# A change to a kernel

A Trainium2 kernel in raw Bass. Each change is traced through the code before it is run; then its result is given, and at the end why.

## The inputs

From the reference program:

~~~python
D_MODEL = 2048
BATCH = 1
SEQ = 256
DEPTH = 1
MIX_WIDTH = D_MODEL
POOL_WIDTH = MIX_WIDTH // 2
POOL_WINDOWS = (2, 4, 8, 16)
POOL_GROUP = POOL_WIDTH // len(POOL_WINDOWS)
FOX_WIDTH = MIX_WIDTH - POOL_WIDTH
FOX_HEADS = 8
FOX_HEAD_DIM = FOX_WIDTH // FOX_HEADS
Q_BLOCK = 128
IN_COLS = POOL_WIDTH + 3 * FOX_WIDTH + FOX_HEADS
N_MEM = 256
XATTN_HEADS = 4
XATTN_HEAD_DIM = D_MODEL // XATTN_HEADS
PEER_HEADS = 8
PEER_KEYS = 128
PEER_EXPERTS = PEER_KEYS * PEER_KEYS
PEER_QUERY_DIM = 256
PEER_HALF = PEER_QUERY_DIM // 2
PEER_TOPK = 16
PEER_TOKEN_CHUNK = 128
EPS = 1e-6
kernel_name = "hymba_pool_fox_peer_layer"
_drawn_inputs = setup_inputs
def setup_inputs(seed: int = 0) -> dict:
    key = jax.random.key(seed)
    ks = jax.random.split(key, 24)
    n = jax.random.normal
    D = D_MODEL
    f32 = jnp.float32
    return {
        "x": n(ks[0], (BATCH, SEQ, D), f32),
        "mem": n(ks[1], (BATCH, N_MEM, D), f32),
        "mix_norm": 1.0 + 0.05 * n(ks[2], (DEPTH, D), f32),
        "w_in": n(ks[3], (DEPTH, D, IN_COLS), f32) * D ** -0.5,
        "b_forget": 3.0 + 0.1 * n(ks[4], (DEPTH, FOX_HEADS), f32),
        "pool_w": n(ks[5], (DEPTH, len(POOL_WINDOWS), POOL_GROUP, POOL_GROUP), f32) * POOL_GROUP ** -0.5,
        "pool_scale": 1.0 + 0.1 * n(ks[6], (DEPTH, POOL_WIDTH), f32),
        "w_out": n(ks[7], (DEPTH, MIX_WIDTH, D), f32) * MIX_WIDTH ** -0.5,
        "xattn_norm": 1.0 + 0.05 * n(ks[8], (DEPTH, D), f32),
        "mem_norm": 1.0 + 0.05 * n(ks[9], (DEPTH, D), f32),
        "xattn_wq": n(ks[10], (DEPTH, D, D), f32) * D ** -0.5,
        "xattn_wk": n(ks[11], (DEPTH, D, D), f32) * D ** -0.5,
        "xattn_wv": n(ks[12], (DEPTH, D, D), f32) * D ** -0.5,
        "xattn_wo": n(ks[13], (DEPTH, D, D), f32) * D ** -0.5,
        "peer_norm": 1.0 + 0.05 * n(ks[14], (DEPTH, D), f32),
        "peer_wq": n(ks[15], (DEPTH, D, PEER_HEADS * PEER_QUERY_DIM), f32) * D ** -0.5,
        "peer_sub_keys": n(ks[16], (DEPTH, PEER_HEADS, 2, PEER_KEYS, PEER_HALF), f32) * PEER_HALF ** -0.5,
        "peer_u": n(ks[17], (DEPTH, PEER_EXPERTS, D), f32) * D ** -0.5,
        "peer_v": n(ks[18], (DEPTH, PEER_EXPERTS, D), f32) * 0.3,
        "final_norm": 1.0 + 0.05 * n(ks[19], (D,), f32),
    }
def setup_inputs(seed=0):
    import zlib
    import numpy as np
    out = dict(_drawn_inputs(seed))
    spreads = {}
    factors = {'b_forget': 24.424, 'xattn_norm': 5.683, 'mem_norm': 4.429, 'peer_norm': 6.705}
    for name, (base, spread) in spreads.items():
        noise = np.random.default_rng([zlib.crc32(name.encode()), seed]).standard_normal(out[name].shape)
        drawn = base * np.exp(spread * noise) if base else spread * noise
        out[name] = __import__('jax').numpy.asarray(drawn.astype(out[name].dtype))
    for name, factor in factors.items():
        out[name] = (out[name] * factor).astype(out[name].dtype)
    return out
~~~

## The kernel

This version passes the check below. Parts that the changes do not touch are left out, as marked.

~~~python
import concourse.bass as bass
from concourse import mybir
from contextlib import ExitStack
class Steps:
    def __init__(self, engine, semaphore, passed=None):
        self.engine, self.semaphore, self.passed, self.n = engine, semaphore, passed, 0
    def __call__(self, instruction, apart=False):
        instruction.then_inc(self.semaphore, 1)
        self.n, self.steps = self.n + 1, self.steps + 1
        self.engine.wait_ge(self.semaphore, self.n)
        if apart:
            self.engine.sem_inc(self.passed, 1)
# ... lines 13 to 23 left out
):
    F32, F32R, BF16, U32 = mybir.dt.float32, mybir.dt.float32r, mybir.dt.bfloat16, mybir.dt.uint32
    ALU, ACT, AX = mybir.AluOpType, mybir.ActivationFunctionType, mybir.AxisListType
    P = 128
    S, D = x.shape[1], x.shape[2]
    TT = S // P
    KT = D // P
    PW = pool_scale.shape[1]
    FH = b_forget.shape[1]
    FD = (D - PW) // FH
    WINDOWS = (2, 4, 8, 16)
    GT = PW // len(WINDOWS) // P
# ... lines 36 to 38 left out
    PH = peer_sub_keys.shape[1]
    KEYS = peer_sub_keys.shape[3]
    TOP = 16
    EPS = 1e-6
    LOW, MASKED = -3.0e38, -1.0e30
    assert TT == 2 and FD == P and XT == 4 and KEYS == P and S == mem.shape[1]
    CW, KC = 512, 2
    CH = KT // KC
    RING = 4
    HALF = CH // 2
    CT = CW // P
    assert HALF == RING
    ITEMS = {}
    at = 0
    for name, cols in (("in", PW + 3 * (D - PW)), ("k", D), ("v", D), ("out", D), ("q", D), ("o", D), ("peer", D)):
        ITEMS[name] = (at, cols // CW)
        at += cols // CW
    LAST = at - 1
    T_IN = (PW + 2 * (D - PW)) // CW
    GROUPS = TT * PH
# ... lines 59 to 61 left out
    KB = 1024
# ... lines 63 to 75 left out
    t2_hi, t2_lo = put("t2_hi", [P, KT, S], F32R, at_t2), put("t2_lo", [P, KT, S], F32R, at_t2 + 16 * KB)
    raw = put("raw", [P, RING, KC, CW], F32, at_raw)
    w_hi = put("w_hi", [P, RING, KC, CW], F32R, at_split)
    w_lo = put("w_lo", [P, RING, KC, CW], F32R, at_split + 16 * KB)
# ... lines 80 to 92 left out
    hn = put("hn", [P, TT, D], F32, at_k)
    foxT = put("foxT", [P, PW // P + 2 * FH, S], F32, at_v)
    memv = put("memv", [P, TT, D], F32, at_v)
    peer_gain = put("peer_gain", [P, D], F32, at_v)
    scores = put("scores", [P, TT, PH * 2 * KEYS], F32, at_v)
# ... lines 98 to 104 left out
    hs = put("hs", [P, 2, TT, CW], F32, at_f)
# ... lines 106 to 109 left out
    pq = put("pq", [P, 2, CT, S], F32, at_f)
# ... lines 111 to 123 left out
    G_MIX, G_MEM, G_X, G_PEER, G_POOL = 0, KT, 2 * KT, 3 * KT, 4 * KT
# ... lines 125 to 129 left out
    rstd = put("rstd", [P, TT], F32)
# ... lines 131 to 159 left out
    dots = put("dots", [P, 2, TOP], F32)
    acts = put("acts", [P, 2, TOP], F32)
# ... lines 162 to 165 left out
    w_q_r, w_o_r, w_peer_r = rows(xattn_wq), rows(xattn_wo), rows(peer_wq)
    u_rows, v_rows = peer_u.rearrange("o n d -> (o n) d"), peer_v.rearrange("o n d -> (o n) d")
    with ExitStack() as ctx:
        acc = ctx.enter_context(nc.psum_tensor("acc", [P, 2, 2, CW], F32))
        misc = ctx.enter_context(nc.psum_tensor("misc", [P, 4, CW], F32))
        def sem(name):
            return ctx.enter_context(nc.semaphore(name))
        mem_landed, small_landed, pool_landed = sem("mem_landed"), sem("small_landed"), sem("pool_landed")
        sk_landed, pgain_landed, fgain_landed, out_landed = sem("sk_landed"), sem("pgain_landed"), sem("fgain_landed"), sem("out_landed")
# ... lines 175 to 181 stand in the diff
        tr_ready, tr_hi, tr_lo = sem("tr_ready"), sem("tr_hi"), sem("tr_lo")
        f_done, fa_ready, fl_ready, cum_ready = sem("f_done"), sem("fa_ready"), sem("fl_ready"), sem("cum_ready")
        diff_ready, poolT_done = sem("diff_ready"), sem("poolT_done")
        qk_done, qk_read, fneg_ready, fexp_done, fp_ready = sem("qk_done"), sem("qk_read"), sem("fneg_ready"), sem("fexp_done"), sem("fp_ready")
        pT_done, pT_copied, fo_done, fo_hi, fo_lo = sem("pT_done"), sem("pT_copied"), sem("fo_done"), sem("fo_hi"), sem("fo_lo")
        h_copied = sem("h_copied")
        xs_done, xneg_ready, xexp_done, xp_ready = sem("xs_done"), sem("xneg_ready"), sem("xexp_done"), sem("xp_ready")
        xpT_done, xpT_copied, xo_done, xo_hi, xo_lo = sem("xpT_done"), sem("xpT_copied"), sem("xo_done"), sem("xo_hi"), sem("xo_lo")
        skT_done, skT_copied, ps_done, scores_ready = sem("skT_done"), sem("skT_copied"), sem("ps_done"), sem("scores_ready")
        u_landed = [sem(f"u_landed{s}") for s in range(4)]
        v_landed = [sem(f"v_landed{s}") for s in range(4)]
        routed, idx_v_ready, nbest_ready, gexp_done = sem("routed"), sem("idx_v_ready"), sem("nbest_ready"), sem("gexp_done")
        dot_done, gelu_done, wts_ready, diag_ready, v_used = sem("dot_done"), sem("gelu_done"), sem("wts_ready"), sem("diag_ready"), sem("v_used")
        y_gained, y_rstd = sem("y_gained"), sem("y_rstd")
        y_done, y_added, y_squared, y_var, y_root, y_ready = sem("y_done"), sem("y_added"), sem("y_squared"), sem("y_var"), sem("y_root"), sem("y_ready")
        dve_step, act_step, pool_step, passed = sem("dve_step"), sem("act_step"), sem("pool_step"), sem("passed")
        x_squared, table_ready, zero_ready, v_added, y_scaled = sem("x_squared"), sem("table_ready"), sem("zero_ready"), sem("v_added"), sem("y_scaled")
        block = ctx.enter_context(nc.Block())
# ... lines 200 to 205 stand in the diff
        PAIR0 = {"x": 0, "mem": PAIRS, "h1": 2 * PAIRS, "h2": 3 * PAIRS}
        BY_DVE = [k for k in range(TOP) if k % 3 == 2]
        BY_PE = [k for k in range(TOP) if k % 3 != 2]
        E0 = ITEMS["peer"][0]
# ... lines 210 to 212 left out
        def _(sp):
# ... lines 214 to 233 left out
            for name, w in (("k", w_k_r), ("v", w_v_r), ("out", w_out_r), ("q", w_q_r)):
                n0, items = ITEMS[name]
                with sp.Fori(0, items) as i:
                    item(i + n0, w, i)
            n0, items = ITEMS["o"]
            item(n0, w_o_r, 0, chunks=range(HALF))
            sp.wait_ge(xpT_done, XH)
            sp.dma_start(skraw[:, :, :], peer_sub_keys[0].rearrange("h c k d -> k (h c) d")).then_inc(sk_landed, 16)
            item(n0, w_o_r, 0, chunks=range(HALF, CH))
            sp.wait_ge(xo_done, 2 * XH)
            sp.dma_start(peer_gain[:, :], peer_norm[0:1, :].to_broadcast([P, D])).then_inc(pgain_landed, 16)
# ... lines 245 to 253 stand in the diff
                    sp.wait_ge((y_scaled, y_ready)[half], c + 1)
                    cols = slice(half * D // 2, (half + 1) * D // 2)
                    sp.dma_start(out[0, c * P:(c + 1) * P, cols], y_out[:, c, cols]).then_inc(out_landed, 16)
            sp.wait_ge(out_landed, 16 * 2 * TT)
        @block.gpsimd
        def _(pool):
# ... lines 260 to 263 left out
            def low_parts(n, half):
                for j in range(half * HALF, half * HALF + HALF, 2):
                    pool.wait_ge(hi_done, n * CH + (j + 1))
                    nc.gpsimd.tensor_tensor(w_lo[:, j % RING, :, :], raw[:, j % RING, :, :],
                                            w_hi[:, j % RING, :, :].bitcast(F32), ALU.subtract).then_inc(lo_even, 1)
# ... lines 269 to 287 left out
            def gather_u(p, q, k, fresh=False):
                if not (fresh and k < 4):
                    wait_apart(pool, dot_done, p * TOP + (k - 3))
                nc.gpsimd.indirect_dma_start(
                    out=u_ring[:, k % 4, :], out_offset=None, in_=u_rows,
                    in_offset=bass.IndirectOffsetOnAxis(ap=idx_u[:, q, k:k + 1], axis=0)).then_inc(u_landed[k % 4], 16)
            def gather_v(g, q, k, fresh=False):
                if not (fresh and k < 4):
                    wait_apart(pool, v_used, g * TOP + (k - 3))
# ... lines 297 to 308 stand in the diff
            pool.wait_ge(routed, 1)
            for part, ks in EARLY:
                if part is not None:
# ... lines 312 to 319 stand in the diff
            pool.wait_ge(idx_v_ready, GROUPS)
            for k in range(TOP):
                if k - 4 in BY_DVE:
                    pool.wait_ge(v_added, BY_DVE.index(k - 4) + 1)
                elif k >= 4:
                    pool.wait_ge(v_used, (GROUPS - 1) * TOP + BY_PE.index(k - 4) + 1)
                else:
                    pool.wait_ge(v_used, (GROUPS - 1) * TOP + k - 3)
# ... lines 328 to 331 left out
        def _(act):
            def high_parts(n, half, first=False, chunks=None):
                for j in chunks or range(half * HALF, half * HALF + HALF):
                    act.wait_ge(raw_landed[j % RING], n * (2 * 16) + 16 * (j // RING + 1))
                    if not first:
                        act.wait_ge(chunk_used, n * CH + (j - RING + 1))
                    nc.scalar.activation(w_hi[:, j % RING, :, :], raw[:, j % RING, :, :], ACT.Copy).then_inc(hi_done, 1)
# ... lines 339 to 386 left out
            for g in range(len(WINDOWS)):
                act.wait_ge(poolT_done, g + 1)
                for dt in range(GT):
                    col = G_POOL + g * GT + dt
                    ins = nc.scalar.activation(t1_hi[:, g * GT + dt, :], misc[:, g, dt * S:(dt + 1) * S], ACT.Copy,
                                               scale=gains[:, col:col + 1])
                ins.then_inc(tr_hi, 1)
            for p in range(PAIRS):
                act.wait_ge(tr_ready, PAIR0["mem"] + p + 1)
                for kk in range(2):
# ... lines 397 to 413 stand in the diff
                    for f in range(FH):
                        act.wait_ge(fo_done, f + 1)
                        nc.scalar.activation(t1_hi[:, PW // P + f, :], misc[:, 2 + f % 2, 0:S], ACT.Copy).then_inc(fo_hi, 1)
# ... lines 417 to 419 left out
            def residual_items(name, hi, gain, pair0, squares0):
                n0, items = ITEMS[name]
# ... lines 422 to 437 left out
            for i in range(items):
# ... lines 439 to 444 left out
                high_parts(n0 + i + 1, 0)
            x_exps(XH - 1)
            for u in range(2 * XH):
                act.wait_ge(xo_done, u + 1)
                nc.scalar.activation(t1_hi[:, 2 * u:2 * u + 2, :], xo_bank(u).rearrange("p (a s) -> p a s", a=2),
# ... lines 450 to 458 stand in the diff
                nc.scalar.activation(exps[:, :], best[:, :], ACT.Exp, bias=neg_best[:, 0:1],
                                     accum_out=exp_sum[:, 0:1]).then_inc(gexp_done, 1)
            def diagonals(g, q, fresh=False):
                act.wait_ge(wts_ready, g + 1)
                for k in range(TOP):
# ... lines 464 to 478 stand in the diff
                    if c or i >= 2:
                        act.wait_ge(y_squared, 4 * c + i - 1)
                    nc.scalar.activation(junk[:, i % 2, :], y_sum[:, c, i * CW:(i + 1) * CW], ACT.Square,
# ... lines 482 to 485 left out
                nc.scalar.activation(y_out[:, c, 0:D // 2], y_out[:, c, 0:D // 2], ACT.Copy, scale=rstd[:, c:c + 1]).then_inc(y_scaled, 1)
            gate_exp(0)
            for i in range(1, items):
# ... lines 489 to 502 stand in the diff
                act.wait_ge(v_used, (GROUPS - 1) * TOP + m - 3)
                nc.scalar.activation(diag[:, m % 4, :], ident[:, :], ACT.Copy, scale=wts[:, 1, k:k + 1]).then_inc(diag_ready, 1)
            finish(1)
        @block.vector
        def _(dve):
            step = Steps(dve, dve_step, passed=passed)
            def low_parts(n, half, chunks=None):
                for j in chunks or range(half * HALF + 1, half * HALF + HALF, 2):
                    dve.wait_ge(hi_done, n * CH + (j + 1))
                    nc.vector.tensor_tensor(w_lo[:, j % RING, :, :], raw[:, j % RING, :, :],
                                            w_hi[:, j % RING, :, :].bitcast(F32), ALU.subtract).then_inc(lo_odd, 1)
            def reciprocal_root(k, sums):
# ... lines 515 to 519 left out
                nc.vector.reciprocal(rstd[:, :], rt[:, :]).then_inc(rstd_ready, 1)
                dve.wait_ge(rstd_ready, k)
            def pair_lo(done, count, bank, hi, lo, kt, gain):
                dve.wait_ge(done, count)
                for kk in range(2):
                    ins = nc.vector.scalar_tensor_tensor(
                        lo[:, bass.ds(kt + kk, 1), :], misc[:, bank:bank + 1, kk * S:(kk + 1) * S],
                        gains[:, bass.ds(kt + (gain + kk), 1)], hi[:, bass.ds(kt + kk, 1), :].bitcast(F32),
# ... lines 528 to 539 stand in the diff
            nc.vector.memset(warm[:, :], 0.0).then_inc(zero_ready, 1)
            nc.vector.memset(wf_hi[:, :, :].bitcast(F32), 0.0).then_inc(zero_ready, 1)
            nc.vector.memset(wf_lo[:, :, :].bitcast(F32), 0.0).then_inc(zero_ready, 1)
            dve.wait_ge(x_landed[1], 16)
            step(nc.vector.tensor_tensor_reduce(out=normed[:, 1, :], in0=h[:, 1, :], in1=h[:, 1, :], scale=1.0, scalar=0.0,
# ... lines 545 to 557 left out
            nc.vector.tensor_tensor(wf_lo[:, :, 0:FH], wf[:, :, :], wf_hi[:, :, 0:FH].bitcast(F32), ALU.subtract).then_inc(wf_ready, 1)
            dve.wait_ge(inv_ready, 1)
            step(nc.vector.reciprocal(inv[:, :, :], inv[:, :, :]))
            with dve.Fori(0, T_IN // 2) as b:
# ... lines 562 to 569 stand in the diff
            dve.wait_ge(fa_ready, 1)
            step(nc.vector.tensor_scalar(fz[:, :], fz[:, :], 0.0, None, ALU.min))
# ... lines 572 to 587 left out
            window_diff(3)
            window_diff(2)
# ... lines 590 to 597 stand in the diff
            step(nc.vector.tensor_tensor_scan(fa[:, :], fones[:, :], fz[:, :], 0.0, ALU.mult, ALU.add))
            step(nc.vector.tensor_scalar(cum[:, :], fa[:, :], -1.0 / FSCALE, None, ALU.mult))
            step(nc.vector.tensor_copy(cum_hi[:, :], cum[:, :]))
            nc.vector.tensor_tensor(cum_lo[:, :], cum[:, :], cum_hi[:, :].bitcast(F32), ALU.subtract).then_inc(cum_ready, 1)
            nc.vector.tensor_copy(sel_r[:, :, :], sel[:, :, :]).then_inc(cum_ready, 1)
# ... lines 603 to 610 stand in the diff
                    u = f * TT + t
                    dve.wait_ge(qk_done, u + 1)
                    nc.vector.tensor_tensor_reduce(
                        out=foxs[:, f, t * P:(2 * t + 1) * P], in0=misc[:, u % 4, 0:(t + 1) * P], in1=mask[:, (1 - t) * P:2 * P],
                        scale=1.0, scalar=LOW, op0=ALU.add, op1=ALU.max, accum_out=fmax[:, f, t:t + 1]).then_inc(qk_read, 1)
            dve.wait_ge(qk_read, FH * TT)
            nc.vector.tensor_scalar(fneg[:, :, :], fmax[:, :, :], -FSCALE, None, ALU.mult).then_inc(fneg_ready, 1)
            for g in range(len(WINDOWS)):
                dve.wait_ge(tr_hi, PAIRS + g + 1)
                for dt in range(GT):
                    col = G_POOL + g * GT + dt
                    ins = nc.vector.scalar_tensor_tensor(
                        t1_lo[:, g * GT + dt, :], misc[:, g, dt * S:(dt + 1) * S], gains[:, col:col + 1],
                        t1_hi[:, g * GT + dt, :].bitcast(F32), ALU.mult, ALU.subtract)
                ins.then_inc(tr_lo, 1)
            for p in range(PAIRS):
                pair_lo(tr_hi, PAIRS + 4 + p + 1, p % 4, t2_hi, t2_lo, 2 * p, G_MEM)
            n0, items = ITEMS["k"]
            def key_items(b):
# ... lines 630 to 637 stand in the diff
            for f in range(FH):
                for t in range(TT):
                    part = foxs[:, f, t * P:(2 * t + 1) * P]
                    ins = nc.vector.tensor_scalar(part, part, frec[:, f, t:t + 1], None, ALU.mult)
                ins.then_inc(fp_ready, 1)
            key_items(1)
            for f in range(FH + 1):
# ... lines 645 to 647 left out
                if f:
                    dve.wait_ge(fo_hi, f)
                    kt = PW // P + f - 1
                    nc.vector.tensor_tensor(t1_lo[:, kt, :], misc[:, 2 + (f - 1) % 2, 0:S], t1_hi[:, kt, :].bitcast(F32),
                                            ALU.subtract).then_inc(fo_lo, 1)
            n0, items = ITEMS["v"]
            with dve.Fori(0, items // 2) as b:
# ... lines 655 to 662 stand in the diff
            def residual_items(name, hi, lo, gain, pair0):
                n0, items = ITEMS[name]
                for i in range(items):
                    low_parts(n0 + i, 1)
                    if i:
                        turn_lo(pair0, i - 1, hi, lo, gain)
                    elif name == "o":
# ... lines 670 to 679 stand in the diff
                    dve.wait_ge(xs_done, i * TT + t + 1)
                    step(nc.vector.tensor_reduce(xmax[:, q, t:t + 1], misc[:, 2 * q + t, 0:S], AX.X, ALU.max))
                    nc.vector.tensor_scalar(xneg[:, q, t:t + 1], xmax[:, q, t:t + 1], xfac[:, t:t + 1], -1.0,
                                            ALU.mult, ALU.mult).then_inc(xneg_ready, 1)
# ... lines 684 to 691 left out
            n0, items = ITEMS["q"]
            for i in range(items):
                low_parts(n0 + i, 1)
                if i:
                    x_max(i - 1)
                    x_norm(i - 1)
                else:
# ... lines 699 to 706 stand in the diff
            def xo_low(u):
                dve.wait_ge(xo_hi, u + 1)
# ... lines 709 to 717 left out
                x_turned(hd)
            for u in range(2 * XH - 4, 2 * XH):
# ... lines 720 to 740 stand in the diff
                step(nc.vector.max(maxima[:, 0:8], values), apart=True)
                nc.vector.max_index(places[:, 0:8], maxima[:, 0:8], values)
# ... lines 743 to 753 stand in the diff
                nc.vector.tensor_scalar(neg_best[:, :], best[:, 0:1], -1.0, None, ALU.mult).then_inc(nbest_ready, 1)
                nc.vector.tensor_scalar(ab[:, 0, :], pos[:, :], 4, None, ALU.logical_shift_right)
                step(nc.vector.tensor_scalar(ab[:, 1, :], pos[:, :], TOP - 1, None, ALU.bitwise_and))
                step(nc.vector.tensor_tensor(hot[:, :, :, :].rearrange("p a k i -> p (a k) i"),
                                             ab[:, :, :].rearrange("p a k -> p (a k)").unsqueeze(2).to_broadcast([P, 2 * TOP, TOP]),
                                             iota[:, :].unsqueeze(1).to_broadcast([P, 2 * TOP, TOP]), ALU.is_equal))
                step(nc.vector.tensor_tensor(hot[:, :, :, :], hot[:, :, :, :],
                                             top_at[:, :, :].unsqueeze(2).to_broadcast([P, 2, TOP, TOP]), ALU.mult))
# ... lines 762 to 767 stand in the diff
            ROUTE_STEPS = 1 + 2 * 4 + 1 + 4 + 1 + 3 + 2
            def weights(g, q, fresh=False):
                dve.wait_ge(gelu_done, g + 1)
                if not fresh:
                    dve.wait_ge(diag_ready, g * TOP - (TOP - 1))
                nc.vector.tensor_tensor(wts[:, q, :], acts[:, q, :], gate[:, q, :], ALU.mult).then_inc(wts_ready, 1)
            def dot_products(g, q, c, ks, first=False):
                for k in ks:
                    dve.wait_ge(u_landed[k % 4], g * (16 * TOP // 4) + 16 * (k // 4 + 1))
                    if not (first and k == 0):
                        dve.wait_ge(dot_done, g * TOP + k)
                    nc.vector.tensor_tensor_reduce(out=product[:, :], in0=u_ring[:, k % 4, :], in1=hn[:, c, :], scale=1.0, scalar=0.0,
                                                   op0=ALU.mult, op1=ALU.add, accum_out=dots[:, q, k:k + 1]).then_inc(dot_done, 1)
            def period(g, q, c, next_c, next_head, second=False, last=False):
                if not second:
                    for s in range(4):
                        dve.wait_ge(v_landed[s], g * (16 * TOP // 4) - 16 * TOP // 4)
                dve.wait_ge(routed, g + 1)
# ... lines 786 to 794 stand in the diff
                for i in range(4):
                    bank = misc[:, i, :] if c == 0 else acc[:, i // 2, i % 2, :]
                    nc.vector.tensor_tensor(y_sum[:, c, i * CW:(i + 1) * CW], bank, base[:, c, i * CW:(i + 1) * CW],
# ... lines 798 to 803 left out
                nc.vector.tensor_scalar(ss[:, c:c + 1], ss[:, c:c + 1], 1.0 / D, EPS, ALU.mult, ALU.add).then_inc(y_var, 1)
                dve.wait_ge(y_root, c + 1)
                nc.vector.reciprocal(rstd[:, c:c + 1], rt[:, c:c + 1]).then_inc(y_rstd, 1)
                dve.wait_ge(y_rstd, c + 1)
                nc.vector.scalar_tensor_tensor(y_out[:, c, D // 2:D], y_sum[:, c, D // 2:D], rstd[:, c:c + 1], final_gain[:, D // 2:D],
                                               ALU.mult, ALU.mult).then_inc(y_ready, 1)
            def two_periods(b, c, next_c, last=False):
# ... lines 811 to 836 stand in the diff
                step.enter(i, 2 * ROUTE_STEPS)
# ... lines 838 to 855 left out
        def _(pe):
            def chunk_ready(n, j):
                pe.wait_ge((lo_even, lo_odd)[j % 2], n * HALF + (j // 2 + 1))
            def products(n, q, hi, lo, turned, between=None, ready=None):
                pe.wait_ge(acc_free, n + 1)
                for j in range(CH):
                    if ready is not None:
                        pe.wait_ge(ready[0], ready[1] + j + 1)
                    chunk_ready(n, j)
                    s = j % RING
                    for kk in range(KC):
                        kt = j * KC + kk
                        first, last = kt == 0, kt == KT - 1
                        if turned:
                            for ct in range(CT):
                                o = acc[:, q, ct // 2, ct % 2 * S:(ct % 2 + 1) * S]
                                wh, wl = (w[:, s, kk, ct * P:(ct + 1) * P] for w in (w_hi, w_lo))
                                nc.tensor.matmul(o, wh, hi[:, kt, :], start=first and ct % 2 == 0, stop=False, skip_group_check=True)
                                nc.tensor.matmul(o, wh, lo[:, kt, :], start=False, stop=False, skip_group_check=True)
                                ins = nc.tensor.matmul(o, wl, hi[:, kt, :], start=False, stop=last and ct % 2 == 1, skip_group_check=True)
                        else:
                            for t in range(TT):
                                o = acc[:, q, t, :]
                                xh, xl = (a[:, kt, t * P:(t + 1) * P] for a in (hi, lo))
                                nc.tensor.matmul(o, xh, w_hi[:, s, kk, :], start=first, stop=False)
                                nc.tensor.matmul(o, xh, w_lo[:, s, kk, :], start=False, stop=False)
                                ins = nc.tensor.matmul(o, xl, w_hi[:, s, kk, :], start=False, stop=last)
# ... lines 883 to 890 stand in the diff
                for kk in range(2):
                    for t in range(TT):
                        ins = nc.tensor.transpose(misc[:, bank, kk * S + t * P:kk * S + (t + 1) * P], src(t, kk), ident[:, :])
                ins.then_inc(tr_ready, 1)
            pe.wait_ge(consts, 1)
            pe.wait_ge(small_landed, 16 * 7)
            nc.tensor.transpose(misc[:, 3, 0:NG], gain_rows[:, :], ident[0:NG, 0:NG]).then_inc(gains_T, 1)
# ... lines 898 to 965 left out
            def turn(name, pair0, i):
                pe.wait_ge(acc_free, ITEMS[name][0] + i + 3)
                for p in range(2):
                    transposes(None, 2 * (i % 2) + p, lambda t, kk: hs[:, i % 2, t, (2 * p + kk) * P:(2 * p + kk + 1) * P],
                               tr_lo, pair0 + 4 + 2 * i + p - 3)
# ... lines 971 to 1017 left out
            n0, items = ITEMS["q"]
            for i in range(items):
                products(n0 + i, i % 2, t2_hi, t2_lo, True, ready=None if i else (tr_lo, PAIR0["h1"] + 4),
                         between=(lambda: x_scores(i - 1)) if i else (lambda: turn("out", PAIR0["h1"], ITEMS["out"][1] - 1)))
# ... lines 1022 to 1024 left out
            for hd in range(XH):
                x_values(hd)
# ... lines 1027 to 1052 stand in the diff
                    nc.tensor.matmul(o, zeros[:, 0:P], zeros[:, :], start=True, stop=False)
                with pe.Fori(c * PH, (c + 1) * PH - c) as g:
                    for k in range(TOP):
                        pe.wait_ge(v_landed[k % 4], g * (16 * TOP // 4) + 16 * (k // 4 + 1))
                        pe.wait_ge(diag_ready, g * TOP + (k + 1))
                        for n, o in enumerate(banks):
                            ins = nc.tensor.matmul(o, diag[:, k % 4, :], v_ring[:, k % 4, n * CW:(n + 1) * CW], start=False, stop=False)
# ... lines 1060 to 1091 left out
~~~

## The check

Each version is built for the chip and then run in the instruction-level simulator with its race detector on. The run must end, and the outputs must be finite and agree with the reference within bounds. A version can fail by a data race, a semaphore race, a deadlock, NaN or inf, wrong values, a read of memory that it has not written, or a refusal by the build. The simulator fills memory that was never written with NaN and refuses most reads of bytes that still belong to an earlier tile.

## Change 1, to the kernel above

~~~diff
--- before.py
+++ after.py
@@ -175,7 +175,7 @@
         x_landed = [sem(f"x_landed{t}") for t in range(TT)]
         raw_landed = [sem(f"raw_landed{s}") for s in range(RING)]
         hi_done, lo_even, lo_odd, chunk_used = sem("hi_done"), sem("lo_even"), sem("lo_odd"), sem("chunk_used")
-        acc_done, acc_free = sem("acc_done"), sem("acc_free")
+        acc_free, half_read = sem("acc_free"), sem("half_read")
         consts, gains_T, gains_ready, wf_hi_done, wf_ready = sem("consts"), sem("gains_T"), sem("gains_ready"), sem("wf_hi_done"), sem("wf_ready")
         inv_ready = sem("inv_ready")
         squares, var_ready, root_ready, rstd_ready, normed_ready = sem("squares"), sem("var_ready"), sem("root_ready"), sem("rstd_ready"), sem("normed_ready")
@@ -200,6 +200,12 @@
         def wait_apart(engine, semaphore, value):
             engine.wait_ge(semaphore, value)
             engine.sem_inc(passed, 1)
+        HW = CW // 2
+        WKC = KC * CW // HW
+        FIRST = ITEMS["peer"][0]
+        def head_chunk(slot, kt, col, width):
+            at = kt * HW + col
+            return slot[:, at // CW, at % CW:at % CW + width]
         def xo_bank(u):
             return acc[:, 1, u % 2, :] if u % 4 < 2 else misc[:, u % 4, :]
         PAIRS = KT // 2
@@ -245,9 +251,14 @@
             with sp.Fori(1, items) as i:
                 item(i + n0, w_o_r, i)
             n0, items = ITEMS["peer"]
-            with sp.Fori(0, items) as i:
+            for j in range(CH):
+                sp.wait_ge((lo_even, lo_odd)[j % 2], n0 * HALF + (j // 2 - 1))
+                kt = j % HALF * WKC
+                sp.dma_start(raw[:, j % RING, :, :].rearrange("p k (a c) -> p (k a) c", c=HW),
+                             w_peer_r[:, kt:kt + WKC, j // HALF * HW:(j // HALF + 1) * HW]).then_inc(raw_landed[j % RING], 16)
+            with sp.Fori(1, items) as i:
                 item(i + n0, w_peer_r, i)
-            sp.wait_ge(scores_ready, items)
+            sp.wait_ge(scores_ready, items + 1)
             sp.dma_start(final_gain[:, :], final_norm.rearrange("(o d) -> o d", o=1).to_broadcast([P, D])).then_inc(fgain_landed, 16)
             for c in range(TT):
                 for half in range(2):
@@ -297,12 +308,12 @@
                 nc.gpsimd.indirect_dma_start(
                     out=v_ring[:, k % 4, :], out_offset=None, in_=v_rows,
                     in_offset=bass.IndirectOffsetOnAxis(ap=idx_v[:, q, k:k + 1], axis=0)).then_inc(v_landed[k % 4], 16)
-            def period(p, q, second=False):
+            def period(p, q):
                 pool.wait_ge(routed, p + 1)
                 pool.wait_ge(idx_v_ready, p)
                 for k in range(TOP):
                     gather_u(p, q, k)
-                    gather_v(p - 1, 1 - q, k, fresh=second)
+                    gather_v(p - 1, 1 - q, k)
             n0, _ = ITEMS["peer"]
             low_parts(n0, 1)
             low_parts(n0 + 1, 0)
@@ -312,8 +323,12 @@
                     low_parts(*part)
                 for k in ks:
                     gather_u(0, 0, k, fresh=True)
-            pool.wait_ge(acc_done, LAST + 1)
-            period(1, 1, second=True)
+            pool.wait_ge(idx_v_ready, 1)
+            pool.wait_ge(chunk_used, LAST * CH + CH)
+            pool.wait_ge(routed, 2)
+            for k in range(TOP):
+                gather_v(0, 0, k, fresh=True)
+                gather_u(1, 1, k)
             with pool.Fori(1, GROUPS // 2) as b:
                 period(b * 2, 0)
                 period(b * 2 + 1, 1)
@@ -397,17 +412,21 @@
                     ins = nc.scalar.activation(t2_hi[:, 2 * p + kk, :], misc[:, p % 4, kk * S:(kk + 1) * S], ACT.Copy,
                                                scale=gains[:, G_MEM + 2 * p + kk:G_MEM + 2 * p + kk + 1])
                 ins.then_inc(tr_hi, 1)
-            high_parts(ITEMS["k"][0], 1)
-            high_parts(ITEMS["k"][0] + 1, 0)
+            n0, _ = ITEMS["k"]
+            high_parts(n0, 1)
+            high_parts(n0 + 1, 0)
             act.wait_ge(fneg_ready, 1)
             for f in range(FH):
+                if f == FH // 2:
+                    high_parts(n0 + 1, 1)
                 for t in range(TT):
                     part = foxs[:, f, t * P:(2 * t + 1) * P]
                     nc.scalar.activation(part, part, ACT.Exp, bias=fneg[:, f, t:t + 1], scale=FSCALE,
                                          accum_out=fsum[:, f, t:t + 1]).then_inc(fexp_done, 1)
+            high_parts(n0 + 2, 0)
             for name in ("k", "v"):
                 n0, items = ITEMS[name]
-                with act.Fori(int(name == "k"), items) as i:
+                with act.Fori(2 if name == "k" else 0, items) as i:
                     high_parts(i + n0, 1)
                     high_parts(i + (n0 + 1), 0)
                 if name == "k":
@@ -450,9 +469,10 @@
                                      ACT.Copy).then_inc(xo_hi, 1)
             residual_items("o", t2_hi, G_PEER, PAIR0["h2"], 8)
             n0, items = ITEMS["peer"]
-            high_parts(n0, 1)
             turn_hi(PAIR0["h2"], ITEMS["o"][1] - 1, t2_hi, G_PEER)
+            high_parts(n0, 1, chunks=(HALF,))
             root(4)
+            high_parts(n0, 1, chunks=range(HALF + 1, CH))
             high_parts(n0 + 1, 0)
             def gate_exp(g):
                 act.wait_ge(nbest_ready, g + 1)
@@ -464,15 +484,16 @@
                     if not (fresh and k < 4):
                         act.wait_ge(v_used, g * TOP + (k - 3))
                     nc.scalar.activation(diag[:, k % 4, :], ident[:, :], ACT.Copy, scale=wts[:, q, k:k + 1]).then_inc(diag_ready, 1)
-            def gelu(g, q):
+            def gelu(g, q, c):
                 act.wait_ge(dot_done, g * TOP + TOP)
-                nc.scalar.activation(acts[:, q, :], dots[:, q, :], ACT.Gelu).then_inc(gelu_done, 1)
-            def period(p, q, first=False, second=False, last=False):
-                if not last:
+                nc.scalar.activation(acts[:, q, :], dots[:, q, :], ACT.Gelu, scale=rstd[:, c:c + 1]).then_inc(gelu_done, 1)
+            def period(p, q, c, second=False, last=False):
+                if not last and not second:
                     gate_exp(p + 1)
-                if not first:
-                    diagonals(p - 1, 1 - q, fresh=second)
-                gelu(p, q)
+                diagonals(p - 1, 1 - q, fresh=second)
+                if second:
+                    gate_exp(p + 1)
+                gelu(p, q, c)
             def finish(c):
                 for i in range(4):
                     act.wait_ge(y_added, 4 * c + i + 1)
@@ -489,14 +510,16 @@
                 high_parts(n0 + i, 1)
                 if i < items - 1:
                     high_parts(n0 + i + 1, 0)
-            period(0, 0, first=True)
-            period(1, 1, second=True)
-            with act.Fori(1, GROUPS // 2 - 1) as b:
-                period(b * 2, 0)
-                period(b * 2 + 1, 1)
+            gate_exp(1)
+            gelu(0, 0, 0)
+            period(1, 1, 0, second=True)
+            for c in range(TT):
+                with act.Fori(c * PH // 2 + 1 - c, (c + 1) * PH // 2 - c) as b:
+                    period(b * 2, 0, c)
+                    period(b * 2 + 1, 1, c)
             finish(0)
-            period(GROUPS - 2, 0)
-            period(GROUPS - 1, 1, last=True)
+            period(GROUPS - 2, 0, 1)
+            period(GROUPS - 1, 1, 1, last=True)
             nc.scalar.activation(warm[:, :], zeros[:, 0:1], ACT.Sqrt).then_inc(table_ready, 1)
             act.wait_ge(wts_ready, GROUPS)
             for m, k in enumerate(BY_PE):
@@ -528,12 +551,12 @@
                         ALU.mult, ALU.subtract)
                 ins.then_inc(tr_lo, 1)
             def evacuate(n, q, dst):
-                dve.wait_ge(acc_done, n + 1)
+                dve.wait_ge(chunk_used, n * CH + CH)
                 nc.vector.tensor_copy(dst, acc[:, q, :, :]).then_inc(acc_free, 1)
             def transposed(q):
                 return acc[:, q, :, :].rearrange("p b (c s) -> p (b c) s", s=S)
             def evacuate_T(n, q, dst):
-                dve.wait_ge(acc_done, n + 1)
+                dve.wait_ge(chunk_used, n * CH + CH)
                 nc.vector.tensor_copy(dst, transposed(q)).then_inc(acc_free, 1)
             dve.wait_ge(consts, 1)
             dve.sem_inc(acc_free, 2)
@@ -562,8 +585,9 @@
                 for q in range(2):
                     n = b * 2 + q
                     low_parts(n, 1)
-                    low_parts(n + 1, 0)
+                    low_parts(n + 1, 0, chunks=(1,))
                     evacuate_T(n, q, foxT[:, bass.ds(n * CT, CT), :])
+                    low_parts(n + 1, 0, chunks=(3,))
             dve.wait_ge(f_done, 1)
             step(nc.vector.tensor_scalar(fz[:, :], misc[0:FH, 0, 0:S], bf[:, 0:1], None, ALU.add))
             nc.vector.scalar_tensor_tensor(fa[:, :], fz[:, :], -1.0, fz[:, :], ALU.mult, ALU.max).then_inc(fa_ready, 1)
@@ -590,8 +614,9 @@
             low_parts(T_IN, 1)
             reciprocal_root(2, 4 * TT)
             nc.vector.tensor_scalar(normed[:, 0, :], normed[:, 0, :], rstd[:, 0:1], None, ALU.mult).then_inc(normed_ready, 1)
-            low_parts(T_IN + 1, 0)
+            low_parts(T_IN + 1, 0, chunks=(1,))
             evacuate(T_IN, 0, foxv[:, :, 0:CW])
+            low_parts(T_IN + 1, 0, chunks=(3,))
             dve.wait_ge(fl_ready, 1)
             step(nc.vector.tensor_tensor(fz[:, :], fz[:, :], fe[:, :], ALU.subtract))
             dve.wait_ge(consts, 6)
@@ -603,8 +628,9 @@
             low_parts(T_IN + 1, 1)
             window_diff(1)
             window_diff(0)
-            low_parts(T_IN + 2, 0)
+            low_parts(T_IN + 2, 0, chunks=(1,))
             evacuate(T_IN + 1, 1, foxv[:, :, CW:2 * CW])
+            low_parts(T_IN + 2, 0, chunks=(3,))
             dve.wait_ge(consts, 6)
             for f in range(FH):
                 for t in range(TT):
@@ -630,8 +656,9 @@
                 for q in range(2):
                     i = b * 2 + q
                     low_parts(i + n0, 1)
-                    low_parts(i + (n0 + 1), 0)
+                    low_parts(i + (n0 + 1), 0, chunks=(1,))
                     evacuate_T(i + n0, q, memk[:, bass.ds(i * CT, CT), :])
+                    low_parts(i + (n0 + 1), 0, chunks=(3,))
             key_items(0)
             dve.wait_ge(fexp_done, FH * TT)
             step(nc.vector.reciprocal(frec[:, :, :], fsum[:, :, :]))
@@ -655,8 +682,9 @@
                 for q in range(2):
                     i = b * 2 + q
                     low_parts(i + n0, 1)
-                    low_parts(i + (n0 + 1), 0)
+                    low_parts(i + (n0 + 1), 0, chunks=(1,))
                     evacuate(i + n0, q, memv[:, :, bass.ds(i * CW, CW)])
+                    low_parts(i + (n0 + 1), 0, chunks=(3,))
             def turn_lo(pair0, i, hi, lo, gain):
                 for p in range(2):
                     pair_lo(tr_hi, pair0 + 4 + 2 * i + p + 1, 2 * (i % 2) + p, hi, lo, 4 * i + 2 * p, gain)
@@ -670,10 +698,16 @@
                         for p in range(4):
                             dve.wait_ge(skT_done, p + 1)
                             nc.vector.tensor_copy(skT[:, 4 * p:4 * p + 4, :], misc[:, p, :].rearrange("p (a s) -> p a s", a=4)).then_inc(skT_copied, 1)
-                    low_parts(n0 + i + 1, 0)
-                    dve.wait_ge(acc_done, n0 + i + 1)
+                    low_parts(n0 + i + 1, 0, chunks=(1,))
+                    dve.wait_ge(chunk_used, (n0 + i) * CH + CH)
                     nc.vector.tensor_tensor(hs[:, i % 2, :, :], acc[:, i % 2, :, :], h[:, :, i * CW:(i + 1) * CW],
                                             ALU.add).then_inc(acc_free, 1)
+                    low_parts(n0 + i + 1, 0, chunks=(3,))
+                    if name == "o":
+                        dve.wait_ge(pgain_landed, 16)
+                        dve.wait_ge(acc_free, n0 + i + 3)
+                        step(nc.vector.tensor_tensor(hn[:, :, i * CW:(i + 1) * CW], hs[:, i % 2, :, :],
+                                                     peer_gain[:, i * CW:(i + 1) * CW].unsqueeze(1).to_broadcast([P, TT, CW]), ALU.mult))
             def x_max(i):
                 q = i % 2
                 for t in range(TT):
@@ -699,8 +733,9 @@
                     turn_lo(PAIR0["h1"], ITEMS["out"][1] - 1, t2_hi, t2_lo, G_X)
                     reciprocal_root(3, 2 * 4 * TT)
                     step(nc.vector.tensor_scalar(xfac[:, :], rstd[:, :], XSCALE, None, ALU.mult))
-                low_parts(n0 + i + 1, 0)
+                low_parts(n0 + i + 1, 0, chunks=(1,))
                 evacuate_T(n0 + i, i % 2, qs[:, i % 2, :, :])
+                low_parts(n0 + i + 1, 0, chunks=(3,))
             def x_turned(hd):
                 dve.wait_ge(xpT_done, hd + 1)
                 nc.vector.tensor_copy(xpT[:, hd % 2, :, :], misc[:, hd % 2, :].rearrange("p (m s) -> p m s", m=TT)).then_inc(xpT_copied, 1)
@@ -720,21 +755,19 @@
                 xo_low(u)
             residual_items("o", t2_hi, t2_lo, G_PEER, PAIR0["h2"])
             n0, items = ITEMS["peer"]
-            low_parts(n0, 1)
             turn_lo(PAIR0["h2"], ITEMS["o"][1] - 1, t2_hi, t2_lo, G_PEER)
             reciprocal_root(4, 3 * 4 * TT)
-            dve.wait_ge(pgain_landed, 16)
-            dve.wait_ge(h_copied, 8)
-            for t in range(TT):
-                step(nc.vector.scalar_tensor_tensor(hn[:, t, :], h[:, t, :], rstd[:, t:t + 1], peer_gain[:, :], ALU.mult, ALU.mult))
-            low_parts(n0 + 1, 0)
-            def peer_scores(i):
-                q = i % 2
+            low_parts(n0, 1, chunks=(HALF + 1,))
+            def peer_scores(b):
+                at, width = (b * HW, HW) if b < 2 else ((b - 1) * CW, CW)
                 for t in range(TT):
-                    dve.wait_ge(ps_done, i * TT + t + 1)
-                    ins = nc.vector.tensor_scalar(scores[:, t, i * CW:(i + 1) * CW], misc[:, 2 * q + t, :], rstd[:, t:t + 1], None, ALU.mult)
+                    dve.wait_ge(ps_done, b * TT + t + 1)
+                    ins = nc.vector.tensor_scalar(scores[:, t, at:at + width], misc[:, 2 * (b % 2) + t, 0:width],
+                                                  rstd[:, t:t + 1], None, ALU.mult)
                 ins.then_inc(scores_ready, 1)
-            evacuate_T(n0, 0, pq[:, 0, :, :])
+            dve.wait_ge(chunk_used, n0 * CH + HALF)
+            nc.vector.tensor_copy(pq[:, 0, 0:2, :], acc[:, 0, 0, :].rearrange("p (c s) -> p c s", s=S)).then_inc(half_read, 1)
+            low_parts(n0, 1, chunks=(HALF + 3,))
             peer_scores(0)
             dve.wait_ge(scores_ready, 1)
             def top16(values, left, maxima, places):
@@ -743,11 +776,13 @@
                 step(nc.vector.match_replace(left, maxima[:, 0:8], values, LOW), apart=True)
                 step(nc.vector.max(maxima[:, 8:16], left), apart=True)
                 step(nc.vector.max_index(places[:, 8:16], maxima[:, 8:16], left), apart=True)
-            def route(g, q, c, head):
+            def route(g, q, c, head, amid=None):
                 step(nc.vector.tensor_copy(cur[:, :, :], scores[:, c, bass.ds(head * (2 * KEYS), 2 * KEYS)].rearrange("p (a k) -> p a k", a=2)),
                      apart=True)
                 for a in range(2):
                     top16(cur[:, a, :], rest[:, a, :], top[:, a, :], top_at[:, a, :])
+                    if a == 0 and amid is not None:
+                        amid()
                 step(nc.vector.tensor_tensor(cand[:, :, :], top[:, 0, :].unsqueeze(2).to_broadcast([P, TOP, TOP]),
                                              top[:, 1, :].unsqueeze(1).to_broadcast([P, TOP, TOP]), ALU.add), apart=True)
                 top16(cand[:, :, :].rearrange("p a b -> p (a b)"), cand_rest[:, :, :].rearrange("p a b -> p (a b)"), best, pos)
@@ -762,6 +797,7 @@
                 step(nc.vector.tensor_reduce(picked[:, :, :], hot[:, :, :, :], AX.X, ALU.add))
                 nc.vector.scalar_tensor_tensor(idx_u[:, q, :], picked[:, 0, :], float(KEYS), picked[:, 1, :],
                                                ALU.mult, ALU.add).then_inc(routed, 1)
+            def gates(g, q):
                 dve.wait_ge(gexp_done, g + 1)
                 step(nc.vector.reciprocal(exp_rec[:, :], exp_sum[:, :]))
                 step(nc.vector.tensor_scalar(gate[:, q, :], exps[:, :], exp_rec[:, 0:1], None, ALU.mult))
@@ -786,9 +822,12 @@
                 nc.vector.tensor_copy(idx_v[:, q, :], idx_u[:, q, :]).then_inc(idx_v_ready, 1)
                 weights(g - 1, 1 - q, fresh=second)
                 dve.wait_ge(wts_ready, g)
+                if second:
+                    dot_products(g, q, c, range(0, 4))
                 if not last:
                     route(g + 1, 1 - q, next_c, next_head)
-                dot_products(g, q, c, range(TOP))
+                    gates(g + 1, 1 - q)
+                dot_products(g, q, c, range(4 if second else 0, TOP))
             def finish(c):
                 dve.wait_ge(y_done, c + 1)
                 base = h if c == 0 else y_sum
@@ -811,26 +850,36 @@
                 head = b * 2 - c * PH
                 period(b * 2, 0, c, c, head + 1)
                 period(b * 2 + 1, 1, c, next_c, (head + 2) if next_c == c else 0, last=last)
-            route(0, 0, 0, 0)
+            route(0, 0, 0, 0, amid=lambda: low_parts(n0 + 1, 0, chunks=(1,)))
+            dve.wait_ge(routed, 1)
             nc.vector.tensor_copy(idx_v[:, 0, :], idx_u[:, 0, :]).then_inc(idx_v_ready, 1)
+            dve.wait_ge(chunk_used, n0 * CH + CH)
+            nc.vector.tensor_copy(pq[:, 0, 2:4, :], acc[:, 0, 1, :].rearrange("p (c s) -> p c s", s=S)).then_inc(acc_free, 1)
+            low_parts(n0 + 1, 0, chunks=(3,))
+            gates(0, 0)
             low_parts(n0 + 1, 1)
             dot_products(0, 0, 0, range(0, 3), first=True)
-            low_parts(n0 + 2, 0)
+            low_parts(n0 + 2, 0, chunks=(1,))
             evacuate_T(n0 + 1, 1, pq[:, 1, :, :])
+            low_parts(n0 + 2, 0, chunks=(3,))
+            peer_scores(1)
             dot_products(0, 0, 0, range(3, 5))
             low_parts(n0 + 2, 1)
-            peer_scores(1)
+            peer_scores(2)
             dot_products(0, 0, 0, range(5, 8))
-            low_parts(n0 + 3, 0)
+            low_parts(n0 + 3, 0, chunks=(1,))
             evacuate_T(n0 + 2, 0, pq[:, 0, :, :])
+            low_parts(n0 + 3, 0, chunks=(3,))
             dot_products(0, 0, 0, range(8, 10))
-            low_parts(n0 + 3, 1)
-            peer_scores(2)
-            dot_products(0, 0, 0, range(10, 12))
-            route(1, 1, 0, 1)
+            route(1, 1, 0, 1, amid=lambda: low_parts(n0 + 3, 1, chunks=(HALF + 1,)))
+            low_parts(n0 + 3, 1, chunks=(HALF + 3,))
+            peer_scores(3)
+            dot_products(0, 0, 0, range(10, 13))
+            gates(1, 1)
             evacuate_T(n0 + 3, 1, pq[:, 1, :, :])
-            peer_scores(3)
-            dot_products(0, 0, 0, range(12, 16))
+            dot_products(0, 0, 0, range(13, 16))
+            peer_scores(4)
+            dve.wait_ge(scores_ready, 5)
             period(1, 1, 0, 0, 2, second=True)
             HB = PH // 2
             with dve.Fori(0, HB - 2) as i:
@@ -883,8 +932,6 @@
                     ins.then_inc(chunk_used, 1)
                     if j == HALF - 1 and between is not None:
                         between()
-                pe.wait_ge(chunk_used, n * CH + CH)
-                pe.sem_inc(acc_done, 1)
             def transposes(pair, bank, src, free=None, count=0):
                 if free is not None:
                     pe.wait_ge(free, count)
@@ -1027,26 +1074,47 @@
                 if hd + 2 < XH:
                     x_turn(hd + 2)
             residual_items("o", t1_hi, t1_lo, PAIR0["h2"], ready=(xo_lo, 0), first=sub_keys)
-            def p_scores(i):
-                q = i % 2
-                pe.wait_ge(acc_free, ITEMS["peer"][0] + i + 3)
-                if i >= 2:
-                    pe.wait_ge(scores_ready, i - 1)
+            def p_scores(b):
+                if b == 0:
+                    pe.wait_ge(half_read, 1)
+                    i, cs = 0, range(0, 2)
+                else:
+                    i, cs = b - 1, (range(CT) if b > 1 else range(2, CT))
+                    pe.wait_ge(acc_free, ITEMS["peer"][0] + i + 3)
+                if b >= 2:
+                    pe.wait_ge(scores_ready, b - 1)
                 for t in range(TT):
-                    for c in range(CT):
-                        ins = nc.tensor.matmul(misc[:, 2 * q + t, c * KEYS:(c + 1) * KEYS], pq[:, q, c, t * P:(t + 1) * P],
+                    for c in cs:
+                        at = (c - cs[0]) * KEYS
+                        ins = nc.tensor.matmul(misc[:, 2 * (b % 2) + t, at:at + KEYS], pq[:, i % 2, c, t * P:(t + 1) * P],
                                                skT[:, i * CT + c, :], start=True, stop=True)
                     ins.then_inc(ps_done, 1)
             n0, items = ITEMS["peer"]
-            products(n0, 0, t2_hi, t2_lo, True, ready=(tr_lo, PAIR0["h2"] + 4),
-                     between=lambda: turn("o", PAIR0["h2"], ITEMS["o"][1] - 1))
-            pe.wait_ge(skT_copied, 4)
-            p_scores(0)
-            products(n0 + 1, 1, t2_hi, t2_lo, True)
-            products(n0 + 2, 0, t2_hi, t2_lo, True, between=lambda: p_scores(1))
-            products(n0 + 3, 1, t2_hi, t2_lo, True, between=lambda: p_scores(2))
-            p_scores(3)
-            pe.wait_ge(scores_ready, items)
+            pe.wait_ge(acc_free, n0 + 1)
+            for j in range(CH):
+                head, s = j // HALF, j % RING
+                if head == 0:
+                    pe.wait_ge(tr_lo, PAIR0["h2"] + 4 + (j + 1) * WKC // 2)
+                chunk_ready(n0, j)
+                for kk in range(WKC):
+                    kt = j % HALF * WKC + kk
+                    for ct in range(2):
+                        o = acc[:, 0, head, ct * S:(ct + 1) * S]
+                        wh, wl = (head_chunk(w[:, s], kk, ct * P, P) for w in (w_hi, w_lo))
+                        nc.tensor.matmul(o, wh, t2_hi[:, kt, :], start=kt == 0 and ct == 0, stop=False, skip_group_check=True)
+                        nc.tensor.matmul(o, wh, t2_lo[:, kt, :], start=False, stop=False, skip_group_check=True)
+                        ins = nc.tensor.matmul(o, wl, t2_hi[:, kt, :], start=False, stop=kt == KT - 1 and ct == 1, skip_group_check=True)
+                ins.then_inc(chunk_used, 1)
+                if j == 0:
+                    turn("o", PAIR0["h2"], ITEMS["o"][1] - 1)
+                if j == HALF:
+                    pe.wait_ge(skT_copied, 4)
+                    p_scores(0)
+            products(n0 + 1, 1, t2_hi, t2_lo, True, between=lambda: p_scores(1))
+            products(n0 + 2, 0, t2_hi, t2_lo, True, between=lambda: p_scores(2))
+            products(n0 + 3, 1, t2_hi, t2_lo, True, between=lambda: p_scores(3))
+            p_scores(4)
+            pe.wait_ge(scores_ready, items + 1)
             for c in range(TT):
                 banks = [misc[:, n, :] for n in range(4)] if c == 0 else [acc[:, n // 2, n % 2, :] for n in range(4)]
                 for o in banks:
~~~

### Trace

**Step 1. Hunks in order.**
- Semaphores: `acc_done` goes, `half_read` comes.
- Helpers `HW`=256, `WKC`=4, `head_chunk`.
- SP: peer item 0 is loaded as 8 chunks of 4 k-tiles × 256 columns. The waits on `scores_ready` become `items + 1`.
- Pool: `period` loses `second`. The group-1 start becomes waits plus a loop of `gather_v(0, 0, k, fresh=True)`, `gather_u(1, 1, k)`.
- ACT: the "k" high parts are spread out. Peer high parts are split around `root(4)`. `gelu` gains `scale=rstd`. In `period`, `gate_exp(p + 1)` moves behind `diagonals` when `second`.
- DVE: evacuations wait on `chunk_used`; `low_parts` is split into chunks (1,) and (3,). `hn` is built unnormalised in "o", and `h_copied` is no longer waited on there. `peer_scores` takes five steps, `route` loses `gates`, and dots 0–3 come before `route` when `second`.
- PE: `acc_done` goes, `p_scores` takes five steps, peer item 0 gets its own loop.

**Step 2. `chunk_used` in place of `acc_done`.** CH=8 and HALF=RING=4. Each chunk's last matmul does `ins.then_inc(chunk_used, 1)`, so item n ends at n*8+8, the value the evacuations wait for. The skill's TensorE page states that matmuls complete in program order, so that increment covers the whole item.

**Step 3. Does the new peer load overwrite a live raw slot?** At j=0 SP waits for `lo_even` ≥ 4·n0−1. The slot's last user is chunk 4 of item n0−1, whose count is 4(n0−1)+3 = 4·n0−1. At j=4 it waits for 4·n0+1, which is chunk 0 of this item. At j=7 it waits for `lo_odd` 4·n0+2, which is chunk 3. The counts agree. A slot viewed `(k a) c` puts k-tile m at m·256, and `head_chunk` uses `kt * HW + col`: the same bytes.

**Step 4. PE item n0.** Chunk j of head 0 reads k-tiles 4j..4j+3, hence pairs up to 2j+1, and waits for `tr_lo` base + 2(j+1): 2, 4, 6, 8. Pairs 6 and 7 come from the `turn` issued after j=0, before chunk 3 needs them. Head h owns bank `acc[:, 0, h]`. `start` is set only at kt=0, ct=0, and ct=1 then finds its bits clear and overwrites. `p_scores(0)` waits for `half_read`, which DVE sets after chunk 3 while PE writes the other bank. No cycle: ACT's chunk 4 needs only chunk 0 used, and DVE's low part 7 needs hi 7, which needs chunk 3.

**Step 5. Five score steps.** Banks alternate 0,1 / 2,3. `p_scores(2)` waits for `scores_ready` 1, (3) for 2, (4) for 3. `pq[:, 0]` is rewritten by item n0+2 after DVE has waited for `ps_done` 4; `pq[:, 1]` by n0+3 after `ps_done` 6. Columns are 0, 256, 512, 1024, 1536. Five increments meet `items + 1` = 5. Does `route(1, 1, 0, 1)` read columns 256–511 too early? They are written by `peer_scores(1)`; later dots wait on `dot_done` of DVE instructions issued after it, and DVE is strict FIFO. That is enough.

**Step 6. `hn` from `hs`.** DVE waits for `pgain_landed` and `acc_free` n0+i+3 (the start value is 2), so `hs` is complete. SP issues the gain load after `xo_done` 8, which PE reaches before item "o" 0 starts, so this wait ends. `rstd` moves into `gelu`, with c=0 for groups 0–7 and c=1 for 8–15: the Fori ranges are 1..3 and 4..6, then 14 and 15. `pq` shares bytes with `hs`; the removed `h_copied` wait used to order the copies of `hs` before that reuse. Who copies is in lines left out, so this stays open.

**Step 7. Group-1 start: does the new Pool order end?** Facts on Pool, in program order: v0, u0, v1, u1, … with blocking waits. `gather_v(0, 0, k, fresh=True)` waits for `v_used` ≥ k−3 when k ≥ 4. `gather_u(1, 1, k)` waits for `dot_done` ≥ 16 + (k−3). The values for u: k=0 needs 13, k=4 needs 17, k=7 needs 20, k=8 needs 21.

DVE in `period(1, 1, 0, 0, 2, second=True)`: `weights(0, 0)`, then `dot_products(g, q, c, range(0, 4))`, which takes `dot_done` from 16 to 20. Then `route(2, 0, …)`, then `gates(2, 0)` with `dve.wait_ge(gexp_done, g + 1)`, that is ≥ 3. Dots 4–15 stand behind it: `dot_products(g, q, c, range(4 if second else 0, TOP))`.

ACT in `period(1, 1, 0, second=True)`: the first branch is skipped by `if not last and not second`. `diagonals(0, 0, fresh=True)` runs to its end, and only then does `gate_exp(2)` raise `gexp_done` to 3.

**Step 8. Running it by hand.** u0–u3 pass at `dot_done` 16. DVE runs dots 0–3 and reaches 20. ACT makes diagonals 0–3 once `wts_ready` is 1, and PE consumes v0 onward.
- Pool k=4: v4 needs `v_used` 1, met; u4 needs 17, met.
- Pool k=7: v7 needs 4, met; u7 needs 20, met.
- Pool k=8: v8 needs 5, met and issued; u8 needs 21, and `dot_done` is 20.

Pool stops there, with v0–v8 issued and v9 behind the blocked u8.

PE's product for k waits on `v_landed[k % 4]`. For k=9 that is slot 1 at 16·3 = 48, a third gather into slot 1, which is v9. PE can finish k=0..8 at most, so `v_used` stays at or below 9. The increment on `v_used` itself is in a line left out; its counting once per k is fixed by the waits `g * TOP + (k - 3)` on both Pool and ACT.

ACT: diagonal k=12 needs `v_used` 9, met; k=13 needs 10, not met. ACT stops inside `diagonals`, and `gate_exp(2)` is not reached.

DVE: `gates(2, 0)` waits for `gexp_done` 3, while `gate_exp(0)` and `gate_exp(1)` give 2. Dot 4, which would bring `dot_done` to 21, lies behind that wait.

**Step 9. Can anything break the ring?** No other engine increments `dot_done` or `gexp_done` in the printed code, and `gate_exp(2)` is called nowhere else. `last` is False, so `route` and `gates` are not skipped. The ring is Pool (u8, dot 4) → DVE (`gates(2)`) → ACT (`diagonals` k=13) → PE (k=9) → Pool (v9 behind u8). Timing does not enter: every wait is on a fixed count. Four early dots release u4–u7 only; diagonal 15 needs v11, which stands behind u8, u9 and u10.

**Step 10. Does the run get that far?** EARLY is left out, but dots and low parts keep their relative order on DVE, and `gates(1, 1)` is fed by `gate_exp(1)` after ACT's last high parts. `ROUTE_STEPS` still counts 18 + 2 = 20 for `route` plus `gates`.

**Step 11. Weighing.** The ring of steps 7–9 is met on every schedule, at the start of the second routing group. The open `h_copied` ordering could show earlier as a race, but its deciding lines are unseen and it is only possible. The forecast is that the run stops with Pool, DVE, ACT and PE waiting on each other.

Verdict before the run: it deadlocks (chance of passing: 4 in 100).

### Result

The version deadlocked.

~~~text
DeadlockException: Deadlock detected!
simulate(): machine quiescent with 15 timeline(s) still parked — deadlock:
  Core 0: DVE waits for ACT, ACT waits for PE, PE waits for PL, PL waits for DVE.
  The program has branches, so an instruction said to be still to come may never run.
  Core 0: DVE is stuck at I-3948 (Reciprocal, kernel.py:802): gexp_done (Sem174) is 2 and must be >= 3. ACT I-2444 (Activation, kernel.py:479) would add 1, but comes 4 instructions after I-2438, where ACT is stuck; 5 more instructions would a
~~~

## Trying a fix

Steps 7 to 9 found this ring. DVE at kernel.py:802 is the reciprocal of `gates(2, 0)`: its `gexp_done` is 2 and must be 3, and ACT I-2444, DVE's missing increment, likely is `gate_exp(2)`, behind the stuck diagonal. The message is cut. A repair must raise it before any diagonal that needs v9; after the first four keeps them early.

~~~diff
--- before.py
+++ after.py
@@ -482,4 +482,6 @@
                 act.wait_ge(wts_ready, g + 1)
                 for k in range(TOP):
+                    if fresh and k == 4:
+                        gate_exp(g + 2)
                     if not (fresh and k < 4):
                         act.wait_ge(v_used, g * TOP + (k - 3))
@@ -492,6 +494,4 @@
                     gate_exp(p + 1)
                 diagonals(p - 1, 1 - q, fresh=second)
-                if second:
-                    gate_exp(p + 1)
                 gelu(p, q, c)
             def finish(c):
~~~

With `fresh`, diagonals 0 to 3 need no slot wait. `gate_exp(2)` then needs only `nbest_ready` 3 from `route(2)`, which follows dots 0 to 3, whose gathers pass at `dot_done` 16. So `gexp_done` reaches 3 before dot 4 is needed, and each group still gets one `gate_exp`. The remaining risk is a later fault the ring hid, such as the ordering of `h` in `finish` without the `h_copied` wait, or values off through `rstd`; a pass is likelier. Chance of passing: 82 in 100.

The patched version passed the check.

The run confirms the cure: `gate_exp(2)` now waits only for counts that DVE raises before `gates(2, 0)`. Nothing ran on a chip. Given up is the overlap of diagonals 4 to 12 with the part of `route(2, …)` up to its increment of `nbest_ready`, since ACT issues them behind `nbest_ready` 3; the first four stay early. Moving `gates(2, 0)` behind the later dots should also break the ring, untested; so "A repair must raise it before any diagonal that needs v9" was stricter than the code demands. The pass does not prove each of the change's other hunks alone.

## Why change 1 failed

The rule comes from the code: each blocking wait holds everything behind it on that engine, so an increment must not stand behind work that needs what its waiter still holds back. Before the change, `period` on ACT called `gate_exp(p + 1)` ahead of all diagonals, so it needed only `nbest_ready` from `route`.

The waits of the ring are on fixed counts, and no printed line outside the ring raises them in time, so a chip should hang as well; this is inferred, not run.

The trace in hindsight. The forecast was right. Steps 7 to 9 decided it, and of their counts the message prints only those of `gexp_done`.

The message does not name which diagonal holds ACT; k=13 in step 8 is arithmetic. Step 8 rested on a left-out line for the `v_used` increment, and step 10 on the unseen EARLY; the run reached this wait, which bears out step 10, and the message's "ACT waits for PE" fits step 8 without printing a count of `v_used`.

The open `h_copied` doubt of step 6 was not reported before the deadlock. The patched version leaves those lines alone and passed the race detector, so the check found no race there.

To carry over. When work is moved across a blocking wait in a kernel with rings shared by several engines, count how many ring slots the work ahead of the wait can release, and check that the increment it awaits is not queued behind instructions needing more.
